# A change to a kernel

A Trainium2 kernel in Tile for eight cores. Each change is traced through the code before it is run; then its result is given, and at the end why.

## The inputs

From the reference program:

~~~python
D_MODEL = 1024
BATCH = 1
SEQ = 512
DEPTH = 1
GRID_W = 64
N_MEM = 256
HEAD_DIM = 64
MIX_WIDTH = D_MODEL
POOL_WIDTH = MIX_WIDTH // 4
POOL_WINDOWS = (2, 4, 8, 16)
POOL_GROUP = POOL_WIDTH // len(POOL_WINDOWS)
MLSTM_WIDTH = MIX_WIDTH // 4
MLSTM_HEADS = MLSTM_WIDTH // HEAD_DIM
MLSTM_CHUNK = 128
MLSTM_CONV = 5
ATTN_Q_WIDTH = MIX_WIDTH // 2
ATTN_Q_HEADS = ATTN_Q_WIDTH // HEAD_DIM
ATTN_KV_HEADS = ATTN_Q_HEADS // 4
ATTN_KV_WIDTH = ATTN_KV_HEADS * HEAD_DIM
Q_BLOCK = 128
ROPE_THETA = 10000.0
IN_SPLITS = (POOL_WIDTH, MLSTM_WIDTH, MLSTM_WIDTH, MLSTM_WIDTH, MLSTM_WIDTH,
             2 * MLSTM_HEADS, 2 * MLSTM_HEADS, ATTN_Q_WIDTH, ATTN_KV_WIDTH, ATTN_KV_WIDTH)
IN_COLS = sum(IN_SPLITS)
CA_HEADS = 4
CA_WIDTH = D_MODEL // 2
CA_HEAD_DIM = CA_WIDTH // CA_HEADS
N_EXPERTS = 16
EC_CAPACITY_FACTOR = 2
D_FF_EXPERT = 2 * D_MODEL
EPS = 1e-6
kernel_name = 'hybrid_pool_mlstm_gqa_ec_encoder'
F32 = jnp.float32
_drawn_inputs = setup_float32
def setup_float32(seed: int = 0) -> dict:
    key = jax.random.key(0)
    ks = jax.random.split(key, 24)
    nrm = lambda k, shape, scale: jax.random.normal(k, shape, F32) * scale
    gain = lambda k, shape: 1.0 + 0.05 * jax.random.normal(k, shape, F32)
    gate_b = jnp.concatenate([nrm(ks[7], (DEPTH, 2 * MLSTM_HEADS), 0.1),
                              3.0 + nrm(ks[8], (DEPTH, 2 * MLSTM_HEADS), 0.5)], axis=-1)
    return {
        'x': nrm(ks[0], (BATCH, SEQ, D_MODEL), 1.0),
        'mem': nrm(ks[1], (BATCH, N_MEM, D_MODEL), 1.0),
        'norm_mix_g': gain(ks[2], (DEPTH, D_MODEL)),
        'w_in': nrm(ks[3], (DEPTH, D_MODEL, IN_COLS), D_MODEL ** -0.5),
        'pool_w': nrm(ks[4], (DEPTH, len(POOL_WINDOWS), POOL_GROUP, POOL_GROUP), POOL_GROUP ** -0.5),
        'pool_scale': gain(ks[5], (DEPTH, POOL_WIDTH)),
        'mlstm_conv_w': nrm(ks[6], (DEPTH, MLSTM_CONV, 2 * MLSTM_WIDTH), MLSTM_CONV ** -0.5),
        'mlstm_gate_b': gate_b,
        'mlstm_norm_g': gain(ks[9], (DEPTH, MLSTM_WIDTH)),
        'q_norm_g': gain(ks[10], (DEPTH, HEAD_DIM)),
        'k_norm_g': gain(ks[11], (DEPTH, HEAD_DIM)),
        'w_out': nrm(ks[12], (DEPTH, MIX_WIDTH, D_MODEL), MIX_WIDTH ** -0.5),
        'norm_mem_g': gain(ks[13], (DEPTH, D_MODEL)),
        'ca_wq': nrm(ks[14], (DEPTH, D_MODEL, CA_WIDTH), D_MODEL ** -0.5),
        'ca_wkv': nrm(ks[15], (DEPTH, D_MODEL, 2 * CA_WIDTH), D_MODEL ** -0.5),
        'ca_wo': nrm(ks[16], (DEPTH, CA_WIDTH, D_MODEL), CA_WIDTH ** -0.5),
        'norm_ffn_g': gain(ks[17], (DEPTH, D_MODEL)),
        'router_w': nrm(ks[18], (DEPTH, D_MODEL, N_EXPERTS), D_MODEL ** -0.5),
        'expert_w_gu': nrm(ks[19], (DEPTH, N_EXPERTS, D_MODEL, 2 * D_FF_EXPERT), D_MODEL ** -0.5),
        'expert_w_down': nrm(ks[20], (DEPTH, N_EXPERTS, D_FF_EXPERT, D_MODEL), D_FF_EXPERT ** -0.5),
        'final_norm_g': gain(ks[21], (D_MODEL,)),
    }
def setup_float32(seed=0):
    import zlib
    import numpy as np
    out = dict(_drawn_inputs(seed))
    spreads = {}
    factors = {'mlstm_norm_g': 3.432,
     'q_norm_g': 8.0,
     'k_norm_g': 8.0,
     'norm_mem_g': 5.399,
     'norm_ffn_g': 3.335}
    for name, (base, spread) in spreads.items():
        noise = np.random.default_rng([zlib.crc32(name.encode()), seed]).standard_normal(out[name].shape)
        drawn = base * np.exp(spread * noise) if base else spread * noise
        out[name] = jnp.asarray(drawn.astype(out[name].dtype))
    for name, factor in factors.items():
        out[name] = (out[name] * factor).astype(out[name].dtype)
    return out
def setup_inputs():
    return {k: jnp.asarray(v).astype(jnp.bfloat16) for k, v in setup_float32(0).items()}
~~~

## The kernel

This version passes the check below. Parts that the changes do not touch are left out, as marked.

~~~python
import math
import numpy as np
import ml_dtypes
import concourse.bass as bass
from concourse import mybir
AF = mybir.ActivationFunctionType
ALU = mybir.AluOpType
BF = mybir.dt.bfloat16
F32 = mybir.dt.float32
X = mybir.AxisListType.X
EPS = 1e-6
G8 = [list(range(8))]
NB1 = 7
NB2 = 7
NB3 = 3
def input_shard_spec():
    ax = ("core_a", "core_b", "hbm")
    return {
        "expert_w_gu": (None, ax, None, None),
        "expert_w_down": (None, ax, None, None),
    }
def _tables():
# ... lines 23 to 44 left out
    for r in range(8):
# ... lines 46 to 52 left out
        icnt[r] = (1.0 / (hi - lo))[None, :]
    return consts, rope, pc, icnt
def kernel(tc, ins, outs):
    nc = tc.nc
    v, s, g, te = nc.vector, nc.scalar, nc.gpsimd, nc.tensor
    consts_np, rope_np, pc_np, icnt_np = _tables()
    consts_d = nc.inline_tensor(consts_np)
# ... lines 60 to 66 left out
    w_in = ins["w_in"][0]
    from contextlib import ExitStack
    with ExitStack() as es:
        keep = es.enter_context(tc.sbuf_pool(name="keep", bufs=1))
        kwx = es.enter_context(ExitStack())
        kw = kwx.enter_context(tc.sbuf_pool(name="kw", bufs=1, side="right"))
        wp1 = es.enter_context(tc.sbuf_pool(name="wp1", bufs=1))
        pp = es.enter_context(tc.psum_pool(name="pp", bufs=1))
        def ps1(name, shape=(128, 512), dt=F32):
            return pp.tile(list(shape), dt, name=name, tag="p1", bufs=5)
        def ps3(name, shape=(128, 512), dt=F32):
            return pp.tile(list(shape), dt, name=name, tag="p3", bufs=3)
        ph1 = es.enter_context(ExitStack())
        ee = ph1.enter_context(tc.sbuf_pool(name="ee", bufs=1))
        e1 = ph1.enter_context(tc.sbuf_pool(name="e1", bufs=1))
        s.preload_act_table_set("natural_log_exp_and_others")
        xs_ = ee.tile([128, 4, 1024], BF, name="x_tok", tag="xt")
        cstb = keep.tile([128, 768], BF, name="cstb")
# ... lines 85 to 87 left out
        g8 = e1.tile([8, 128], BF, name="g8")
        s.dma_start(out=g8[:], in_=ins["norm_mix_g"][0].rearrange("(k p) -> k p", p=128))
        s.dma_start(out=cstb[:, 128:768], in_=consts_d[:, 128:768])
        identb = cstb[:, 0:128]
        trib = cstb[:, 384:512]
        def seg(dst, col):
            nc.sync.dma_start(out=dst, in_=w_in[:, col].rearrange("(k p) c -> p k c", p=128))
        def ds(a, n):
            return bass.ds(a, n)
        WC = ee.tile([128, 8, 3, 128], BF, name="WC")
        WV = ee.tile([128, 8, 144], BF, name="WV")
# ... lines 99 to 107 left out
        rope = e1.tile([128, 1024], F32, name="rope")
        ropec = e1.tile([128, 2, 72], F32, name="ropec")
        nc.sync.dma_start(out=ropec[:], in_=rope_d[:, :].rearrange("p (a b) -> p a b", a=2))
        pct = e1.tile([128, 8], F32, name="pct")
        g.dma_start(out=pct[:], in_=pc_d[ds(pid, 1), :, :].rearrange("o p c -> p (o c)"))
        icnt = e1.tile([128, 256], F32, name="icnt")
        g.dma_start(out=icnt[64:128, :], in_=icnt_d[ds(pid, 1), :, :].rearrange("o p c -> p (o c)"))
        g24 = e1.tile([24, 128], BF, name="g24")
        small_b = e1.tile([128, 16], BF, name="small_b")
# ... lines 117 to 124 left out
        mgb = e1.tile([128, 64], BF, name="mgb")
# ... lines 126 to 129 left out
        gb_b = e1.tile([128, 16], BF, name="gb_b")
        g.dma_start(out=gb_b[:], in_=ins["mlstm_gate_b"][0:1, :].to_broadcast([128, 16]))
        pw_b = e1.tile([128, 64], BF, name="pw_b")
        g.dma_start(out=pw_b[64:128, :], in_=ins["pool_w"][0][ds(hh, 1), :, :].rearrange("o c e -> c (o e)"))
        memb = e1.tile([128, 1024], BF, name="memb")
        nc.sync.dma_start(out=memb[:], in_=ins["mem"][0][ds(half * 128, 128), :])
        wkv = e1.tile([128, 8, 256], BF, name="wkv")
        nc.sync.dma_start(out=wkv[:], in_=ins["ca_wkv"][0][:, ds(hh * 256, 256)].rearrange("(k p) c -> p k c", p=128))
        xo = e1.tile([64, 1024], BF, name="xo")
        nc.sync.dma_start(out=xo[:], in_=x_d[ds(pid * 64, 64), :])
        WA = kw.tile([128, 4, 1024], BF, name="WA")
        WB = kw.tile([128, 4, 1024], BF, name="WB")
# ... lines 142 to 145 left out
        WQ = kw.tile([128, 8, 512], BF, name="WQ")
        nc.sync.dma_start(out=WQ[:], in_=ins["ca_wq"][0].rearrange("(k p) c -> p k c", p=128))
        rw_b = keep.tile([128, 8, 16], BF, name="rw_b")
# ... lines 149 to 163 left out
        def slot(i):
            if NB1 + NB2 <= i < NB1 + NB2 + NB3:
                return wp2[1], "w3", NB3
            if i < NB1 or NB1 + NB2 + NB3 <= i < 2 * NB1 + NB2 + NB3:
                return wp1, "w1", NB1
            return wp2[0], "w2", NB2
        def piece(t, src, z, gated=False):
            nh = t.shape[1] // 2
            ins_ = nc.sync.dma_start(out=t[:, z * nh:(z + 1) * nh, :], in_=src[:, z * nh:(z + 1) * nh, :])
            deps = [prev[-3].ins.name] if len(prev) >= 3 else []
            if gated:
                deps += gate_on
            for nm in deps:
                tc.add_manual_dep(ins_.ins, nm, mybir.DependencyInfo(mybir.DependencyClass.Sync, mybir.DependencyReason.DATA), reason="throttle")
            prev.append(ins_)
        def chunk(i):
            kind, e, q = order[i]
            pool, tag, nb = slot(i)
            if kind == "d":
                t = pool.tile([128, 16, 256], BF, name=f"w_{kind}{e}{q}", tag=tag, bufs=nb)
                src = wd_d[e][:, q * 256:(q + 1) * 256].rearrange("(c p) n -> p c n", p=128)
            else:
                t = pool.tile([128, 8, 512], BF, name=f"w_{kind}{e}{q}", tag=tag, bufs=nb)
                off = q * 512 + (2048 if kind == "u" else 0)
                src = gu_d[e][:, off:off + 512].rearrange("(k p) f -> p k f", p=128)
            chunks[order[i]] = t
            return t, src
        def more(n=1, gated=False):
            for _ in range(n):
                i = nld[0]
                if i >= len(order):
                    return
                nld[0] += 1
                if order[i][0] == "d":
                    if order[i][1] == 0:
                        pair = [chunk(i), chunk(i + 1)]
                        for z in range(2):
                            for t, sr in pair:
                                piece(t, sr, z)
                    continue
                t, sr = chunk(i)
                for z in range(2):
                    piece(t, sr, z, gated and z == 1)
                gated = False
        more(NB1)
        identf_t = keep.tile([128, 128], F32, name="identf")
        cst = e1.tile([128, 512], F32, name="cst")
        g.tensor_copy(identf_t[:], cstb[:, 0:128])
        g.tensor_copy(cst[:, 0:256], cstb[:, 128:384])
        g.tensor_copy(cst[:, 256:512], cstb[:, 512:768])
        identf = identf_t[:]
        rotm = cst[:, 0:128]
        blk = cst[:, 128:256]
        tinf = cst[:, 256:384]
        tinb = cst[:, 384:512]
        onesf = keep.tile([128, 128], F32, name="onesf")
        v.memset(onesf[:], 1.0)
        onesb = keep.tile([128, 128], BF, name="onesb")
        v.memset(onesb[:], 1.0)
        epst = keep.tile([128, 1], F32, name="epst")
        v.memset(epst[:], EPS)
        wsrc = e1.tile([128, 512], BF, name="wsrc", tag="P", bufs=4)
        v.memset(wsrc[:], 0.0)
        for i in range(10):
            pw = ps3(f"warm{i}")
            te.matmul(pw[:], lhsT=wsrc[:, 0:128], rhs=wsrc[:], start=True, stop=True)
        gains = keep.tile([128, 4, 8], F32, name="gains")
        pgn = ps1("pgn", (128, 8), BF)
        te.transpose(pgn[:], g8[:], identb[0:8, 0:8])
        v.tensor_copy(gains[:, 0, :], pgn[:])
        small = e1.tile([128, 16], F32, name="small")
        iota64 = keep.tile([128, 64], F32, name="iota64")
        YA = e1.tile([64, 8, 2, 64], BF, name="YA")
        YB = e1.tile([128, 8, 2, 64], BF, name="YB")
        ssq = e1.tile([128, 4], F32, name="ssq")
        xh = ee.tile([128, 8, 512], BF, name="xh")
        xl = ee.tile([128, 8, 512], BF, name="xl")
        g.tensor_copy(small[:], small_b[:])
        g.tensor_single_scalar(small[0:64, 0:1], small[0:64, 0:1], 0.125, ALU.mult)
        qk = e1.tile([128, 516], F32, name="qk")
        g.memset(qk[:, 0:2], 0.0)
        g.memset(qk[:, 514:516], 0.0)
        gbf = e1.tile([128, 16], F32, name="gbf")
        g.tensor_copy(gbf[:], gb_b[:])
        pwf = e1.tile([128, 64], F32, name="pwf")
        g.tensor_copy(pwf[64:128, :], pw_b[64:128, :])
        uo = e1.tile([128, 272], F32, name="uo")
        g.memset(uo[64:128, :], 0.0)
        Gp = e1.tile([128, 4, 2, 32], F32, name="Gp")
        g.memset(Gp[:], 0.0)
        zc = e1.tile([64, 1], F32, name="zc")
        g.memset(zc[:], 0.0)
        mhalf = keep.tile([128, 1], F32, name="mhalf")
        g.memset(mhalf[:], -0.5)
        tiny = keep.tile([128, 1], F32, name="tiny")
        g.memset(tiny[:], 1e-36)
        selt = e1.tile([64, 2, 128], BF, name="selt")
# ... lines 261 to 263 left out
        selc = e1.tile([64, 2], BF, name="selc")
# ... lines 265 to 267 left out
        mkd = e1.tile([128, 2, 2, 256], BF, name="mkd")
# ... lines 269 to 275 left out
        vh = e1.tile([128, 4, 64], BF, name="vh")
        vl = e1.tile([128, 4, 64], BF, name="vl")
        mv = e1.tile([128, 4, 65], F32, name="mv")
# ... lines 279 to 283 left out
        nidb = keep.tile([128, 128], BF, name="nidb")
        g.tensor_single_scalar(nidb[:], identb, -1024.0, ALU.mult)
        g.iota(iota64[:], pattern=[[1, 64]], base=-1024, channel_multiplier=0, allow_small_or_imprecise_dtypes=True)
        half2 = half * 2
        oth2 = 2 - half * 2
        nhalf = 1 - half
        ms1 = es.enter_context(ExitStack())
        ET = mybir.EngineType
        ms1.enter_context(tc.manual_schedule(engines={nc.tensor.engine, nc.vector.engine, nc.scalar.engine}))
        def s5(name, dt=F32):
            return e1.tile([128, 512], dt, name=name, tag="s512", bufs=9)
        def square(i):
            scr = ee.tile([128, 1024], BF, name="sqscr", tag="sqs")
            s.activation(scr[:], xs_[:, i, :], AF.Square, accum_out=ssq[:, i:i + 1])
        square(0)
        square(1)
        for k in range(8):
            pt = (ps1 if k < 5 else ps3)(f"xT{k}", (128, 512), BF)
            for i in range(4):
                te.transpose(pt[:, i * 128:(i + 1) * 128], xs_[:, i, k * 128:(k + 1) * 128], identb)
            s.activation(xh[:, k, :], pt[:], AF.Copy, scale=gains[:, 0, k:k + 1])
            v.scalar_tensor_tensor(xl[:, k, :], pt[:], gains[:, 0, k:k + 1], xh[:, k, :], ALU.mult, ALU.subtract)
        square(2)
        square(3)
        def proj(c, p=None, part=(0, 1)):
            p = p or ps1(f"proj{c}")
            for z in part:
                for k in range(8):
                    te.matmul(p[:], lhsT=WC[:, k, c, :], rhs=(xh, xl)[z][:, k, :], start=(z == 0 and k == 0), stop=(z == 1 and k == 7))
            return p
        p2 = proj(1)
        rcol = e1.tile([128, 4], F32, name="rcol")
        s.activation(rcol[:], ssq[:], AF.Ln, bias=epst[:], scale=1.0 / 1024)
        s.activation(rcol[:], rcol[:], AF.Exp, scale=-0.5)
        m64 = e1.tile([128, 4], BF, name="m64")
        v.tensor_scalar(m64[:], ssq[:], 64 * EPS / 1024, 64 * EPS * EPS, ALU.mult, ALU.add)
        pmb = ps1("pmb")
        for i in range(4):
            te.transpose(pmb[:, i * 128:(i + 1) * 128], rcol[:, i:i + 1].to_broadcast([128, 128]), identf)
        rb = e1.tile([128, 512], F32, name="rb")
        s.copy(rb[:], pmb[:])
# ... lines 325 to 327 left out
        for tp in range(1, 3):
            v.scalar_tensor_tensor(cv[:], qk[:, tp:tp + 512], small[:, 1 + tp:2 + tp], cv[:], ALU.mult, ALU.add)
        pvs = [ps3(f"pv{z}", (128, 2, 256)) for z in range(2)]
        vall = e1.tile([128, 4, 144], F32, name="vall")
        for i in range(4):
# ... lines 333 to 337 left out
        def vsc(z):
            v.tensor_tensor(vall[:, 2 * z:2 * z + 2, :], pvs[z][:, :, 0:144], rcol[:, 2 * z:2 * z + 2].unsqueeze(2).to_broadcast([128, 2, 144]), ALU.mult)
# ... lines 340 to 343 left out
        v.tensor_scalar_max(sg[:], cv[:], -80.0)
        s.activation(sg[:], sg[:], AF.Exp, scale=-1.0)
        s.activation(sg[:], sg[:], AF.Ln, bias=onesf[:, 0:1])
        vsc(1)
        G16 = e1.tile([128, 4, 16], F32, name="G16")
        v.tensor_tensor(G16[:], vall[:, :, 128:144], gbf[:].unsqueeze(1).to_broadcast([128, 4, 16]), ALU.add)
        Gs4 = e1.tile([128, 4, 4], F32, name="Gs4")
        v.tensor_copy(Gs4[:].unsqueeze(3), G16[:].rearrange("p i (a b) -> p i a b", b=4)[:, :, :, ds(hh, 1)])
        ab = e1.tile([128, 4, 2], F32, name="ab")
        s.activation(ab[:], Gs4[:, :, 2:4], AF.Abs)
        s.activation(ab[:], ab[:], AF.Exp, scale=-1.0)
        s.activation(ab[:], ab[:], AF.Ln, bias=onesf[:, 0:1])
        s.activation(sg[:], sg[:], AF.Exp, scale=-1.0)
        lf = e1.tile([128, 2, 4], F32, name="lf")
        v.scalar_tensor_tensor(lf[:].rearrange("p d i -> p i d"), Gs4[:, :, 2:4], 0.0, ab[:], ALU.min, ALU.subtract)
        lfs = e1.tile([128, 2, 5], F32, name="lfs")
# ... lines 360 to 368 left out
        MK = e1.tile([128, 512], BF, name="MK")
        MQ = e1.tile([128, 256], BF, name="MQ")
        MQL = e1.tile([128, 256], BF, name="MQL")
        p1 = ps1("proj0")
        pF = ps1("pF", (128, 2, 4))
        for n in range(16):
            if n == 13:
                te.matmul(pF[:, 0, :], lhsT=tinf, rhs=lf[:, 0, :], start=True, stop=False)
                te.matmul(pF[:, 1, :], lhsT=tinb, rhs=lf[:, 1, :], start=False, stop=False)
                te.matmul(pF[:, 0, :], lhsT=onesf[:], rhs=lfs[:, 0, 0:4], start=False, stop=False)
                te.matmul(pF[:, 1, :], lhsT=onesf[:], rhs=lfs[:, 1, 1:5], start=False, stop=True)
            te.matmul(p1[:], lhsT=WC[:, n % 8, 0, :], rhs=(xh, xl)[n // 8][:, n % 8, :], start=(n == 0), stop=(n == 15))
        v.tensor_tensor(Gp[:, :, :, 0], Gs4[:, :, 0:2], pF[:].rearrange("p d i -> p i d"), ALU.subtract)
        sq1 = s5("sq1")
        s.activation(sq1[:], p1[:], AF.Square)
        a1 = s5("a1")
        s.activation(a1[:], p1[:], AF.Copy, scale=small[:, 0:1])
        t1 = s5("t1")
        g.tensor_tensor(t1[:], a1[:], rope[:, 0:512], ALU.mult)
# ... lines 388 to 394 left out
        KVs = e1.tile([128, 256], F32, name="KVs")
        pg = ps1("pg", (64, 512))
        for i in range(4):
            te.transpose(pg[:, i * 128:(i + 1) * 128], Gp[:, i, :, :].rearrange("p a b -> p (a b)"), identf)
        Mr = e1.tile([64, 512], F32, name="Mr", tag="s512", bufs=9)
        v.tensor_tensor_scan(Mr[0:32, :], zc[0:32, 0:1].to_broadcast([32, 512]), pg[0:32, :], 0.0, ALU.max, ALU.max)
        v.tensor_tensor_scan(Mr[32:64, ::-1], zc[32:64, 0:1].to_broadcast([32, 512]), pg[32:64, ::-1], 0.0, ALU.max, ALU.max)
        MOb = e1.tile([64, 256], BF, name="MOb")
        v.tensor_copy(MOb[:], Mr[0:64, ds(half * 256, 256)])
        Fo = e1.tile([128, 2, 2], F32, name="Fo")
        v.tensor_copy(Fo[:], pF[:, :, ds(half2, 2)].rearrange("p d i -> p i d"))
        Gg = e1.tile([128, 3, 2], F32, name="Gg")
# ... lines 407 to 410 left out
        for i in range(4):
            te.matmul(pss[:, i * 128:(i + 1) * 128], lhsT=m64[:, i:i + 1].to_broadcast([128, 128]), rhs=identb, start=(i == 0), stop=False)
        te.matmul(pss[:], lhsT=blk, rhs=sq1[:], start=False, stop=True)
        rs1 = s5("rs1")
        s.activation(rs1[:], pss[:], AF.Ln, scale=1.0 / 64)
        s.activation(rs1[:], rs1[:], AF.Exp, scale=-0.5)
        pra = ps1("pra")
        te.matmul(pra[:], lhsT=rotm, rhs=a1[:], start=True, stop=True)
        pmt = ps1("pmt", (128, 8, 128), BF)
        memT = e1.tile([128, 8, 128], BF, name="memT", tag="s512", bufs=9)
        for k in range(8):
            te.transpose(pmt[:, k, :], memb[:, k * 128:(k + 1) * 128], identb)
        s.copy(memT[:], pmt[:])
        t2 = s5("t2")
# ... lines 425 to 428 left out
        QQ = e1.tile([128, 512], BF, name="QQ")
        KK = e1.tile([128, 512], BF, name="KK")
        QL = e1.tile([128, 512], BF, name="QL")
        mvr = MOb[:].unsqueeze(1).to_broadcast([64, 2, 256])
        pA = []
        for gi, sel in enumerate((selt[:, 0, :], selt[:, 1, :], selt[:, ds(nhalf, 1), :].rearrange("p o c -> p (o c)"))):
            p = ps1(f"parg{gi}", (128, 2, 256))
            te.matmul(p[:], lhsT=sel, rhs=mvr, start=True, stop=(gi == 2))
            if gi < 2:
                te.matmul(p[:], lhsT=identb, rhs=mkd[:, gi], start=False, stop=True)
            pA.append(p)
        hp = slice(64, 128)
# ... lines 441 to 447 left out
        for z in range(2):
            for jj in range(2):
                js = slice(z * 256 + jj * 128, z * 256 + jj * 128 + 128)
                te.matmul(pSs[z][:, jj, :], lhsT=MK[:, js], rhs=MQ[:], start=True, stop=False)
                te.matmul(pSs[z][:, jj, :], lhsT=MK[64:128, js], rhs=MQL[64:128, :], start=False, stop=True)
        late = ee.tile([128, 4, 2, 256], F32, name="late", tag="xt")
        argt = [late[:, d] for d in range(3)]
        def exparg(d):
            for j in range(2):
                s.activation(argt[d][:, j, :], pA[d][:, j, :], AF.Exp, bias=Gg[:, d, j:j + 1])
        nmx = [e1.tile([128, 1], F32, name=f"nmx{i}") for i in range(4)]
        rsm = [e1.tile([128, 1], F32, name=f"rsm{i}") for i in range(4)]
        Ps_ = [None] * 4
        def score(i):
            sc = ps3(f"sc{i}")
            te.matmul(sc[:], lhsT=QQ[:, i * 128:(i + 1) * 128], rhs=KK[:], start=True, stop=False)
            te.matmul(sc[:], lhsT=QL[64:128, i * 128:(i + 1) * 128], rhs=KK[64:128, :], start=False, stop=True)
            return sc
        def softm(i, sc):
            v.tensor_reduce(nmx[i][:], sc[:], X, ALU.max, negate=True)
            P = e1.tile([128, 512], BF, name=f"P{i}", tag="P", bufs=4)
            s.activation(P[:], sc[:], AF.Exp, bias=nmx[i][:], accum_out=rsm[i][:])
            Ps_[i] = P
        def psc_(i):
            v.reciprocal(rsm[i][:], rsm[i][:])
            v.tensor_single_scalar(Ps_[i][:], Ps_[i][:], rsm[i][:], ALU.mult)
        def amul(d):
            v.tensor_tensor(argt[d], argt[d], pSs[d // 2][:], ALU.mult)
# ... lines 476 to 492 left out
        def pvm(d, blocks, j0, dsl, first=False, last=False):
            for n, (qb, jj) in enumerate(blocks):
                te.matmul(pO[:, qb, dsl, :], lhsT=argt[d][:, jj, qb * 128:(qb + 1) * 128], rhs=mv[:, ds(j0 + jj, 1), :].rearrange("p o c -> p (o c)"),
                          start=(first and n == 0), stop=(last and n == len(blocks) - 1))
# ... lines 497 to 504 left out
        fm = e1.tile([128, 2, 2], F32, name="fm")
# ... lines 506 to 508 left out
        PP = e1.tile([128, 4, 272], F32, name="PP")
        pl = e1.tile([128, 256], F32, name="pl")
# ... lines 511 to 516 left out
        PT = e1.tile([128, 4, 512], BF, name="PT")
        pkv = ps1("pkv", (128, 2, 256))
        pav = ps1("pav", (64, 512))
        def ptr(i):
            ptp = ps3(f"ptp{i}", (128, 4, 128), BF)
            for j in range(4):
                te.transpose(ptp[:, j, :], Ps_[i][:, j * 128:(j + 1) * 128], identb)
            (s.copy if i % 2 == 0 else v.tensor_copy)(PT[:, :, i * 128:(i + 1) * 128], ptp[:])
        def pvi(i):
            n = 0
            for VV in (vh, vl):
                for j in range(4):
                    te.matmul(pav[:, i * 128:(i + 1) * 128], lhsT=VV[:, j, :], rhs=PT[:, j, i * 128:(i + 1) * 128], start=(n == 0), stop=(n == 7))
                    n += 1
# ... lines 531 to 533 left out
        rd = e1.tile([128, 2, 2], F32, name="rd")
# ... lines 535 to 537 left out
        hs = e1.tile([128, 2, 2, 64], F32, name="hs")
        v.tensor_tensor(hs[:], pO[:, :, :, 0:64], rd[:].unsqueeze(3).to_broadcast([128, 2, 2, 64]), ALU.mult)
        hsum = e1.tile([128, 2, 64], F32, name="hsum")
        v.tensor_tensor(hsum[:], hs[:, :, 0, :], hs[:, :, 1, :], ALU.add)
        ptr(1)
        hsq = e1.tile([128, 2, 64], F32, name="hsq")
        hss = e1.tile([128, 2], F32, name="hss")
# ... lines 545 to 554 left out
        gate = e1.tile([128, 2, 64], F32, name="gate")
        v.tensor_tensor(gate[:], po[:, :, 0:64], rcol[:, ds(half2, 2)].unsqueeze(2).to_broadcast([128, 2, 64]), ALU.mult)
        v.tensor_scalar_max(gate[:], gate[:], -80.0)
        s.activation(gate[:], gate[:], AF.Exp, scale=-1.0)
        s.activation(gate[:], gate[:], AF.Ln, bias=onesf[:, 0:1])
        s.activation(gate[:], gate[:], AF.Exp, scale=-1.0)
        s.activation(hss[:], hss[:], AF.Ln, bias=epst[:], scale=1.0 / 64)
        s.activation(hss[:], hss[:], AF.Exp, scale=-0.5)
        ptr(2)
        ptr(3)
# ... lines 565 to 568 left out
        yt = e1.tile([128, 2, 2, 64], BF, name="yt")
# ... lines 570 to 572 left out
        def yaw(z):
            zs = slice(4 * z, 4 * z + 4)
            pz = pav[:, z * 256:(z + 1) * 256].rearrange("p (S t) -> p S t", S=4)
            s.copy(YA[:, zs, 0, :], pz)
            v.tensor_tensor(YA[:, zs, 1, :], pz, YA[:, zs, 0, :], ALU.subtract)
        yaw(0)
        ppl = ps1("ppl", (128, 256))
        te.matmul(ppl[hp, :], lhsT=pwf[hp, :], rhs=pl[hp, :], start=True, stop=True)
        ypl = e1.tile([128, 4, 64], F32, name="ypl")
        s.activation(ypl[hp], ppl[hp, :].rearrange("p (S t) -> p S t", S=4), AF.Copy, scale=small[hp, 6:7])
        s.copy(YB[hp, ds(half * 4, 4), 0, :], ypl[hp])
        v.tensor_tensor(YB[hp, ds(half * 4, 4), 1, :], ypl[hp], YB[hp, ds(half * 4, 4), 0, :], ALU.subtract)
        pyt = ps1("pyt", (64, 2, 256), BF)
        for hl in range(2):
            for qb in range(2):
                te.transpose(pyt[:, hl, qb * 128:(qb + 1) * 128], yt[:, hl, qb], identb)
        v.tensor_copy(YB[0:64, ds(half * 4, 4), :, :], pyt[:].rearrange("p a (S t) -> p S a t", S=4))
        pvi(2)
# ... lines 591 to 598 left out
        KVg = keep.tile([128, 8, 256], F32, name="KVg")
        RA = keep.tile([128, 4, 128], BF, name="RA")
        RB = keep.tile([128, 8, 128], BF, name="RB")
# ... lines 602 to 608 left out
        xoT = keep.tile([128, 8, 64], F32, name="xoT")
        pxo = ps1("pxo", (128, 8, 64), BF)
        for k in range(8):
            te.transpose(pxo[:, k, :], xo[:, k * 128:(k + 1) * 128], identb[0:64, 0:64])
        v.tensor_copy(xoT[:], pxo[:])
        pgn2 = ps1("pgn2", (128, 24), BF)
        te.transpose(pgn2[:], g24[:], identb[0:24, 0:24])
        v.tensor_copy(gains[:, 1:4, :], pgn2[:].rearrange("p (a b) -> p a b", a=3))
        ms1.close()
        ph1.close()
        wp2[0] = es.enter_context(tc.sbuf_pool(name="wp2", bufs=1, reuse_waits="tile"))
        keep2 = es.enter_context(tc.sbuf_pool(name="keep2", bufs=1, reuse_waits="tile"))
        WO = keep2.tile([128, 4, 1024], BF, name="WO")
        more(3)
        nc.sync.dma_start(out=WO[:], in_=ins["ca_wo"][0].rearrange("(h p) n -> p h n", p=128))
        more(NB2 - 4)
        ph2 = es.enter_context(ExitStack())
        e2 = ph2.enter_context(tc.sbuf_pool(name="e2", bufs=1, reuse_waits="tile"))
        ms2 = es.enter_context(ExitStack())
        ms2.enter_context(tc.manual_schedule(engines={nc.tensor.engine, nc.vector.engine, nc.scalar.engine}))
        Vh = e2.tile([128, 4, 256], BF, name="Vh")
        Vl = e2.tile([128, 4, 256], BF, name="Vl")
# ... lines 631 to 633 left out
        RBs = e2.tile([128, 4, 128], BF, name="RBs")
        hv = (slice(0, 4), slice(4, 8))
        px1 = [ps3(f"px1{z}", (128, 4, 64)) for z in range(2)]
        v.tensor_tensor(RBs[:], RB[:, 0:4, :], RB[:, 4:8, :], ALU.add)
        for W, Rr, first in ((WB, RBs, True), (WA, RA, False)):
            for z in range(2):
                for m in range(4):
                    n = 0
                    for j in range(4):
                        for hl in range(2):
                            te.matmul(px1[z][:, m, :], lhsT=W[:, j, (4 * z + m) * 128:(4 * z + m + 1) * 128], rhs=Rr[:, j, hl * 64:(hl + 1) * 64],
                                      start=(first and n == 0 and m == 0), stop=(not first and n == 7 and m == 3))
                            n += 1
        def gb(i, z):
            return gains[:, i, hv[z]].unsqueeze(2).to_broadcast([128, 4, 64])
        x1T = [e2.tile([128, 4, 64], F32, name=f"x1T{z}") for z in range(2)]
        hg = [e2.tile([128, 4, 64], F32, name=f"hg{z}") for z in range(2)]
        hgh = [e2.tile([128, 4, 64], BF, name=f"hgh{z}") for z in range(2)]
        hgl = [e2.tile([128, 4, 64], BF, name=f"hgl{z}") for z in range(2)]
        sq2 = [e2.tile([128, 4, 64], BF, name=f"sq2{z}") for z in range(2)]
# ... lines 654 to 662 left out
        for z, hl in ((0, hgh), (0, hgl), (1, hgh), (1, hgl)):
            for h in range(4):
                for k in range(4):
                    te.matmul(pq[:, h, :], lhsT=WQ[:, 4 * z + k, h * 128:(h + 1) * 128], rhs=hl[z][:, k, :], start=(n == 0 and h == 0 and k == 0), stop=(n == 3 and k == 3 and h == 3))
            n += 1
        kwx.close()
        wp2[1] = es.enter_context(tc.sbuf_pool(name="wp3", bufs=1, side="right", reuse_waits="tile"))
        def rstd_mm(sqs, nm):
            p = ps1(f"pst_{nm}", (64, 1))
            for k in range(8):
                te.matmul(p[:], lhsT=sqs[k // 4][:, k % 4, :], rhs=onesb[:, 0:1], start=(k == 0), stop=(k == 7))
            return p
        def rstd_act(p, nm):
            r = e2.tile([64, 1], F32, name=f"r_{nm}")
            s.activation(r[:], p[:], AF.Ln, bias=epst[0:64, :], scale=1.0 / 1024)
            s.activation(r[:], r[:], AF.Exp, scale=-0.5)
            return r
        pr2 = rstd_mm(sq2, "n2")
        cq = e2.tile([128, 4, 64], F32, name="cq")
# ... lines 682 to 684 left out
        r2s = e2.tile([64, 1], F32, name="r2s")
        v.tensor_single_scalar(r2s[:], r2[:], 128 ** -0.5, ALU.mult)
        def warm(n, pw):
            for _ in range(n):
                te.matmul(pw[:], lhsT=identb, rhs=WO[:, 0, 0:512], start=True, stop=True)
        psc = [ps1(f"psc{z}", (64, 256)) for z in range(4)]
        nmc = [e2.tile([64, 1], F32, name=f"nmc{h}") for h in range(4)]
        rsc = [e2.tile([64, 1], F32, name=f"rsc{h}") for h in range(4)]
        Pc = [e2.tile([64, 256], BF, name=f"Pc{h}") for h in range(4)]
        wmA = ps3("wmA")
        pct_ = ps3("pcT", (128, 8, 64), BF)
        PcT = e2.tile([128, 8, 64], BF, name="PcT")
        for h in range(4):
            for mh in range(2):
                te.matmul(psc[h][:, mh * 128:(mh + 1) * 128], lhsT=cq[:, h, :], rhs=KVg[:, mh * 4 + h // 2, (h % 2) * 128:(h % 2) * 128 + 128], start=True, stop=True)
        for h in range(4):
            v.tensor_reduce(nmc[h][:], psc[h][:], X, ALU.max, negate=True)
            v.tensor_single_scalar(nmc[h][:], nmc[h][:], r2s[:], ALU.mult)
            s.activation(Pc[h][:], psc[h][:], AF.Exp, bias=nmc[h][:], scale=r2s[:], accum_out=rsc[h][:])
        for h in range(4):
            v.reciprocal(rsc[h][:], rsc[h][:])
            v.tensor_single_scalar(Pc[h][:], Pc[h][:], rsc[h][:], ALU.mult)
            for mh in range(2):
                te.transpose(pct_[:, mh * 4 + h, :], Pc[h][:, mh * 128:(mh + 1) * 128], identb[0:64, 0:64])
            warm(1, wmA)
        v.tensor_copy(PcT[:], pct_[:])
# ... lines 711 to 718 left out
        oh = e2.tile([128, 4, 64], BF, name="oh")
        ol = e2.tile([128, 4, 64], BF, name="ol")
        v.tensor_copy(oh[:], pco[:])
        v.tensor_tensor(ol[:], pco[:], oh[:], ALU.subtract)
        px2 = [ps3(f"px2{z}", (128, 4, 64)) for z in range(2)]
        x2T = keep2.tile([128, 8, 64], F32, name="x2T")
        h3 = [e2.tile([128, 4, 64], F32, name=f"h3{z}") for z in range(2)]
        sq3 = [e2.tile([128, 4, 64], BF, name=f"sq3{z}") for z in range(2)]
        h3h = [e2.tile([128, 4, 64], BF, name=f"h3h{z}") for z in range(2)]
        h3l = [e2.tile([128, 4, 64], BF, name=f"h3l{z}") for z in range(2)]
        for z in range(2):
            for hl in (oh, ol):
                for m in range(4):
                    for h in range(4):
                        te.matmul(px2[z][:, m, :], lhsT=WO[:, h, (4 * z + m) * 128:(4 * z + m + 1) * 128], rhs=hl[:, h, :],
                                  start=(hl is oh and m == 0 and h == 0), stop=(hl is ol and m == 3 and h == 3))
        for z in range(2):
            v.tensor_tensor(x2T[:, hv[z], :], px2[z][:], x1T[z][:], ALU.add)
# ... lines 737 to 742 left out
        def rmm(z, hl, n):
            for k in range(4):
                te.matmul(plg[:], lhsT=hl[z][:, k, :], rhs=rw_b[:, 4 * z + k, :], start=(n == 0 and k == 0), stop=(n == 3 and k == 3))
        rmm(0, h3h, 0)
        rmm(0, h3l, 1)
        for k in range(4):
            te.transpose(ph3[0][:, k, :], h3h[0][:, k, :], identb)
        rmm(1, h3h, 2)
        rmm(1, h3l, 3)
        pr3 = rstd_mm(sq3, "n3")
        for k in range(4):
            te.transpose(ph3[1][:, k, :], h3h[1][:, k, :], identb)
        r3 = rstd_act(pr3, "n3")
        lmx = e2.tile([64, 1], F32, name="lmx")
        lsm = e2.tile([64, 1], F32, name="lsm")
        v.tensor_reduce(lmx[:], plg[:], X, ALU.max, negate=True)
        v.tensor_single_scalar(lmx[:], lmx[:], r3[:], ALU.mult)
        aff = e2.tile([64, 16], F32, name="aff")
        s.activation(aff[:], plg[:], AF.Exp, bias=lmx[:], scale=r3[:], accum_out=lsm[:])
        v.reciprocal(lsm[:], lsm[:])
        v.tensor_single_scalar(aff[:], aff[:], lsm[:], ALU.mult)
        H3 = e2.tile([64, 1024], BF, name="H3")
        s.activation(H3[:, 0:512], ph3[0][:].rearrange("p k d -> p (k d)"), AF.Copy, scale=r3[:])
        h3i = v.tensor_single_scalar(H3[:, 512:1024], ph3[1][:].rearrange("p k d -> p (k d)"), r3[:], ALU.mult)
        AG = keep2.tile([128, 4, 16], F32, name="AG")
        HG = keep2.tile([128, 4, 1024], BF, name="HG", tag="HG")
        with tc.collective(replica_groups=G8, shared_outs=[AG[:], HG[:]], sems=2) as cc:
            ia = cc.remote_dma_broadcast_einops(AG[:], aff[:], remote_sem=cc.sems[0], repeat="R (p j) e -> S (R p) j e", sizes={"j": 4})
            ib = cc.remote_dma_broadcast_einops(HG[:], H3[:], remote_sem=cc.sems[1], repeat="R (p j) e -> S (R p) j e", sizes={"j": 4})
            cc.wait_inc(cc.sems[0], ia, acquire=[AG[:]])
            cc.wait_inc(cc.sems[1], ib, acquire=[HG[:]])
        gate_on.append(h3i.ins.name)
        more(1, gated=True)
        more(NB3)
        ac = e2.tile([128, 4, 2], F32, name="ac")
        v.tensor_copy(ac[:], AG[:, :, ds(pid * 2, 2)])
        nac = e2.tile([128, 4, 2], F32, name="nac")
        v.tensor_single_scalar(nac[:], ac[:], -1.0, ALU.mult)
        wmB = ps3("wmB")
        warm(8, wmB)
        pab = [ps1(f"pab{e}") for e in range(2)]
        for e in range(2):
            for j in range(4):
                te.transpose(pab[e][:, j * 128:(j + 1) * 128], ac[:, j, e:e + 1].to_broadcast([128, 128]), identf)
        cntv = e2.tile([128, 4], F32, name="cntv")
        cnts = e2.tile([128, 4], F32, name="cnts")
        warm(10, wmB)
        for j in range(4):
            sc0 = e2.tile([128, 512], BF, name=f"cs0{j}", tag="cs0", bufs=2)
            v.tensor_scalar(sc0[:], pab[0][:], ac[:, j, 0:1], 0.0, ALU.is_gt, ALU.add, accum_out=cntv[:, j:j + 1])
            sc1 = e2.tile([128, 512], BF, name=f"cs1{j}", tag="cs1", bufs=2)
            s.activation(sc1[:], pab[1][:], AF.Sign, bias=nac[:, j, 1:2], accum_out=cnts[:, j:j + 1])
        mskb = e2.tile([128, 4, 2], BF, name="mskb")
# ... lines 796 to 798 left out
        psl = ps1("psl", (128, 8))
        te.matmul(psl[:, 0:8], lhsT=trib, rhs=mb, start=True, stop=False)
        te.matmul(psl[:, 0:8], lhsT=nidb[:], rhs=mb, start=False, stop=False)
        te.matmul(psl[:, 2:8], lhsT=onesb[:], rhs=mb[:, 0:6], start=False, stop=False)
        te.matmul(psl[:, 4:8], lhsT=onesb[:], rhs=mb[:, 0:4], start=False, stop=False)
        te.matmul(psl[:, 6:8], lhsT=onesb[:], rhs=mb[:, 0:2], start=False, stop=True)
        Ps = [e2.tile([128, 4, 64], BF, name=f"Ps{z}") for z in range(2)]
        for z in range(2):
            v.tensor_tensor(Ps[z][:], iota64[:].unsqueeze(1).to_broadcast([128, 4, 64]), psl[:, 4 * z:4 * z + 4].unsqueeze(2).to_broadcast([128, 4, 64]), ALU.is_equal)
        xe = keep2.tile([128, 8, 128], BF, name="xe")
        pxs = [ps3(f"pxs{kk}", (128, 4, 128)) for kk in range(2)]
        def disp(kk, j):
            for k in range(4):
                te.matmul(pxs[kk][:, k, :], lhsT=HG[:, j, (4 * kk + k) * 128:(4 * kk + k + 1) * 128],
                          rhs=Ps[j // 2][:, 2 * (j % 2):2 * (j % 2) + 2, :].rearrange("p e s -> p (e s)"),
                          start=(j == 0 and k == 0), stop=(j == 3 and k == 3))
        for j in range(4):
            disp(0, j)
# ... lines 817 to 820 left out
        v.tensor_copy(xe[:, 4:6], pxs[1][:, 0:2])
        s.copy(xe[:, 6:8], pxs[1][:, 2:4])
        Pg = e2.tile([128, 8, 64], BF, name="Pg")
        for z in range(2):
            g.tensor_tensor(Pg[:, 4 * z:4 * z + 4], Ps[z][:], ac[:, 2 * z:2 * z + 2, :].rearrange("p j e -> p (j e)").unsqueeze(2).to_broadcast([128, 4, 64]), ALU.mult)
        ms2.close()
        Gs = keep2.tile([128, 8, 16, 4], BF, name="Gs")
        def scatter_matrix():
            pgs = ps1("pgs", (128, 4, 128), BF)
            for j in range(4):
                te.transpose(pgs[:, j, :], Pg[:, 2 * j:2 * j + 2, :].rearrange("p e s -> p (e s)"), identb)
            for j in range(4):
                v.tensor_copy(Gs[:, :, :, j], pgs[:, j, :].rearrange("p (S q) -> p S q", S=8))
        scatter_matrix()
        ph2.close()
        e3 = es.enter_context(tc.sbuf_pool(name="e3", bufs=1, reuse_waits="tile"))
        act = [e3.tile([128, 16, 64], BF, name=f"act{e}") for e in range(2)]
        for e in range(2):
            for q in range(4):
                wg, wu = chunks[("g", e, q)], chunks[("u", e, q)]
                pgu = ps1(f"pgu{e}{q}", (128, 2, 4, 64))
                for z, w in ((0, wg), (1, wu)):
                    for c in range(4):
                        for k in range(8):
                            te.matmul(pgu[:, z, c, :], lhsT=w[:, k, c * 128:(c + 1) * 128], rhs=xe[:, k, e * 64:(e + 1) * 64], start=(k == 0), stop=(k == 7))
                    more()
                sl_ = e3.tile([128, 4, 64], F32, name="silu", tag="silu", bufs=2)
                s.activation(sl_[:], pgu[:, 0], AF.Silu)
                v.tensor_tensor(act[e][:, q * 4:(q + 1) * 4, :], sl_[:], pgu[:, 1], ALU.mult)
        s.preload_act_table_set("natural_log_exp_and_others")
        x3g = e3.tile([128, 8, 64], F32, name="x3g")
        sq4 = e3.tile([128, 8, 64], BF, name="sq4")
        p4 = ps3("p4", (64, 1))
        pf = [ps3(f"pf{z}", (64, 4, 128)) for z in range(2)]
        HGw = xe[:].rearrange("p k c -> p (k c)")[:, 0:512]
        Gsf = Gs[:].rearrange("p S q j -> p S (q j)")
        RPs = {}
        pys = {}
        def down(q, zs=(0, 1)):
            if 0 in zs:
                pys[q] = ps1(f"py{q}", (128, 256))
            py = pys[q]
            for z in zs:
                for c in range(8 * z, 8 * z + 8):
                    for e in range(2):
                        te.matmul(py[e * 64:(e + 1) * 64, :], lhsT=act[e][:, c, :], rhs=chunks[("d", e, q)][:, c, :],
                                  start=(c == 0), stop=(c == 15), tile_position=(0, e * 64))
        def send(q):
            more(2)
            py = pys[q]
            ysb = e3.tile([128, 256], BF, name=f"ysb{q}", tag="ysb", bufs=2)
            v.tensor_copy(ysb[:, 0:128], py[:, 0:128])
            s.copy(ysb[:, 128:256], py[:, 128:256])
            PO = e3.tile([128, 8, 2, 64], BF, name=f"PO{q}", tag="PO", bufs=2)
            for z in range(2):
                pc_ = ps1(f"pc{q}{z}", (128, 8, 64))
                te.matmul(pc_[:], lhsT=ysb[:, z * 128:(z + 1) * 128], rhs=Gsf, start=True, stop=True)
                (v.tensor_copy if z == 0 else s.copy)(PO[:, :, z, :], pc_[:])
            RP = e3.tile([128, 8, 128], BF, name=f"RP{q}")
            with tc.collective(replica_groups=G8, shared_outs=[RP[:]], sems=1) as cc:
                inc = cc.remote_dma_broadcast_einops(RP[:], PO[:].rearrange("p S m t -> p S (m t)"), remote_sem=cc.sems[0], rearrange="R P S F -> S P R F")
                cc.wait_inc(cc.sems[0], inc, acquire=[RP[:]])
            RPs[q] = RP
        wmC = ps3("wmC")
        def busy(n):
            for _ in range(n):
                te.matmul(wmC[:], lhsT=identb, rhs=HGw, start=True, stop=True)
        def combine(q):
            pm = ps1(f"pm{q}", (128, 2, 64))
            for r in range(8):
                te.matmul(pm[:].rearrange("p a b -> p (a b)"), lhsT=identb, rhs=RPs[q][:, r, :], start=(r == 0), stop=(r == 7))
            sl2 = slice(2 * q, 2 * q + 2)
            x3 = e3.tile([128, 2, 64], F32, name=f"x3{q}", tag="x3", bufs=2)
            v.tensor_tensor(x3[:], pm[:], x2T[:, sl2, :], ALU.add)
            s.activation(sq4[:, sl2, :], x3[:], AF.Square)
            v.tensor_tensor(x3g[:, sl2, :], x3[:], gains[:, 3, sl2].unsqueeze(2).to_broadcast([128, 2, 64]), ALU.mult)
            for k in range(2 * q, 2 * q + 2):
                te.matmul(p4[:], lhsT=sq4[:, k, :], rhs=onesb[:, 0:1], start=(k == 0), stop=(k == 7))
            for k in range(2 * q, 2 * q + 2):
                te.transpose(pf[k // 4][:, k % 4, :], x3g[:, k, :], identf)
        down(0)
        send(0)
        down(1)
        send(1)
        busy(6)
        down(2, (0,))
        combine(0)
        busy(4)
        down(2, (1,))
        send(2)
        down(3, (0,))
        combine(1)
        busy(4)
        down(3, (1,))
        send(3)
        combine(2)
        combine(3)
        r4 = e3.tile([64, 1], F32, name="r4")
        s.activation(r4[:], p4[:], AF.Ln, bias=epst[0:64, :], scale=1.0 / 1024)
        s.activation(r4[:], r4[:], AF.Exp, scale=-0.5)
        FO = [e3.tile([64, 256], BF, name=f"FO{z}") for z in range(4)]
        for z in (0, 2, 1, 3):
            sf = pf[z // 2][:, 2 * (z % 2):2 * (z % 2) + 2, :].rearrange("p k d -> p (k d)")
            if z < 2:
                s.activation(FO[z][:], sf, AF.Copy, scale=r4[:])
            else:
                v.tensor_single_scalar(FO[z][:], sf, r4[:], ALU.mult)
        zo = (0, 2, 1, 3)
        FG = [e3.tile([128, 4, 256], BF, name=f"FG{z}") for z in range(4)]
        with tc.collective(replica_groups=G8, shared_outs=[f[:] for f in FG], sems=4) as cc:
            incs = [cc.remote_dma_broadcast_einops(FG[z][:], FO[z][:], remote_sem=cc.sems[z], repeat="R (p j) e -> S (R p) j e", sizes={"j": 4})
                    for z in zo]
            for i, z in enumerate(zo):
                cc.wait_inc(cc.sems[z], incs[i], acquire=[FG[z][:]])
        for i, z in enumerate(zo):
            (nc.sync, s)[i % 2].dma_start(out=outs[0][0].rearrange("(q j) d -> q j d", j=4)[:, :, z * 256:(z + 1) * 256], in_=FG[z][:])
~~~

## The check

Each version is built for the chip and then run in the instruction-level simulator with its race detector on. The run must end, and the outputs must be finite and agree with the reference within bounds. A version can fail by a data race, a semaphore race, a deadlock, NaN or inf, wrong values, a read of memory that it has not written, or a refusal by the build. The simulator fills memory that was never written with NaN and refuses most reads of bytes that still belong to an earlier tile. Tile gives a tile its slot at its first write; tiles of one tag take their slots in the order in which the code first writes them, while other ready work may be reordered; a deadlock over slots is found when the kernel is built.

## Change 1, to the kernel above

~~~diff
--- before.py
+++ after.py
@@ -203,7 +203,7 @@
                     continue
                 t, sr = chunk(i)
                 for z in range(2):
-                    piece(t, sr, z, gated and z == 1)
+                    piece(t, sr, z, gated)
                 gated = False
         more(NB1)
         identf_t = keep.tile([128, 128], F32, name="identf")
@@ -772,8 +772,8 @@
             cc.wait_inc(cc.sems[0], ia, acquire=[AG[:]])
             cc.wait_inc(cc.sems[1], ib, acquire=[HG[:]])
         gate_on.append(h3i.ins.name)
-        more(1, gated=True)
-        more(NB3)
+        more(1)
+        more(NB3, gated=True)
         ac = e2.tile([128, 4, 2], F32, name="ac")
         v.tensor_copy(ac[:], AG[:, :, ds(pid * 2, 2)])
         nac = e2.tile([128, 4, 2], F32, name="nac")
@@ -833,6 +833,8 @@
                 v.tensor_copy(Gs[:, :, :, j], pgs[:, j, :].rearrange("p (S q) -> p S q", S=8))
         scatter_matrix()
         ph2.close()
+        ms3 = es.enter_context(ExitStack())
+        ms3.enter_context(tc.manual_schedule(engines={nc.tensor.engine, nc.vector.engine, nc.scalar.engine}))
         e3 = es.enter_context(tc.sbuf_pool(name="e3", bufs=1, reuse_waits="tile"))
         act = [e3.tile([128, 16, 64], BF, name=f"act{e}") for e in range(2)]
         for e in range(2):
@@ -848,10 +850,10 @@
                 s.activation(sl_[:], pgu[:, 0], AF.Silu)
                 v.tensor_tensor(act[e][:, q * 4:(q + 1) * 4, :], sl_[:], pgu[:, 1], ALU.mult)
         s.preload_act_table_set("natural_log_exp_and_others")
-        x3g = e3.tile([128, 8, 64], F32, name="x3g")
+        x3g = e3.tile([128, 8, 64], BF, name="x3g")
         sq4 = e3.tile([128, 8, 64], BF, name="sq4")
         p4 = ps3("p4", (64, 1))
-        pf = [ps3(f"pf{z}", (64, 4, 128)) for z in range(2)]
+        pf = ps3("pf", (64, 8, 128), BF)
         HGw = xe[:].rearrange("p k c -> p (k c)")[:, 0:512]
         Gsf = Gs[:].rearrange("p S q j -> p S (q j)")
         RPs = {}
@@ -885,7 +887,11 @@
         def busy(n):
             for _ in range(n):
                 te.matmul(wmC[:], lhsT=identb, rhs=HGw, start=True, stop=True)
-        def combine(q):
+        FO = [e3.tile([64, 256], BF, name=f"FO{z}") for z in range(4)]
+        FG = [e3.tile([128, 4, 256], BF, name=f"FG{z}") for z in range(4)]
+        def pq_(q):
+            return pf[:, 2 * q:2 * q + 2, :].rearrange("p k d -> p (k d)")
+        def combine_a(q):
             pm = ps1(f"pm{q}", (128, 2, 64))
             for r in range(8):
                 te.matmul(pm[:].rearrange("p a b -> p (a b)"), lhsT=identb, rhs=RPs[q][:, r, :], start=(r == 0), stop=(r == 7))
@@ -894,39 +900,40 @@
             v.tensor_tensor(x3[:], pm[:], x2T[:, sl2, :], ALU.add)
             s.activation(sq4[:, sl2, :], x3[:], AF.Square)
             v.tensor_tensor(x3g[:, sl2, :], x3[:], gains[:, 3, sl2].unsqueeze(2).to_broadcast([128, 2, 64]), ALU.mult)
+        def combine_b(q):
             for k in range(2 * q, 2 * q + 2):
                 te.matmul(p4[:], lhsT=sq4[:, k, :], rhs=onesb[:, 0:1], start=(k == 0), stop=(k == 7))
             for k in range(2 * q, 2 * q + 2):
-                te.transpose(pf[k // 4][:, k % 4, :], x3g[:, k, :], identf)
+                te.transpose(pf[:, k, :], x3g[:, k, :], identb)
         down(0)
         send(0)
         down(1)
         send(1)
-        busy(6)
+        busy(3)
         down(2, (0,))
-        combine(0)
-        busy(4)
+        combine_a(0)
         down(2, (1,))
         send(2)
+        combine_b(0)
+        combine_a(1)
         down(3, (0,))
-        combine(1)
-        busy(4)
+        combine_b(1)
         down(3, (1,))
         send(3)
-        combine(2)
-        combine(3)
+        combine_a(2)
+        combine_b(2)
+        busy(6)
+        combine_a(3)
+        combine_b(3)
         r4 = e3.tile([64, 1], F32, name="r4")
         s.activation(r4[:], p4[:], AF.Ln, bias=epst[0:64, :], scale=1.0 / 1024)
         s.activation(r4[:], r4[:], AF.Exp, scale=-0.5)
-        FO = [e3.tile([64, 256], BF, name=f"FO{z}") for z in range(4)]
-        for z in (0, 2, 1, 3):
-            sf = pf[z // 2][:, 2 * (z % 2):2 * (z % 2) + 2, :].rearrange("p k d -> p (k d)")
+        zo = (0, 2, 1, 3)
+        for z in zo:
             if z < 2:
-                s.activation(FO[z][:], sf, AF.Copy, scale=r4[:])
+                s.activation(FO[z][:], pq_(z), AF.Copy, scale=r4[:])
             else:
-                v.tensor_single_scalar(FO[z][:], sf, r4[:], ALU.mult)
-        zo = (0, 2, 1, 3)
-        FG = [e3.tile([128, 4, 256], BF, name=f"FG{z}") for z in range(4)]
+                v.tensor_single_scalar(FO[z][:], pq_(z), r4[:], ALU.mult)
         with tc.collective(replica_groups=G8, shared_outs=[f[:] for f in FG], sems=4) as cc:
             incs = [cc.remote_dma_broadcast_einops(FG[z][:], FO[z][:], remote_sem=cc.sems[z], repeat="R (p j) e -> S (R p) j e", sizes={"j": 4})
                     for z in zo]
~~~

### Trace

1. The hunks, in order.
 - `piece(t, sr, z, gated)`: both halves of a gated chunk wait on `gate_on`.
 - `more(1)` then `more(NB3, gated=True)`: the gate moves from one chunk index to the next (tags w2, w3).
 - `ms3` is entered before pool `e3`: the tensor, vector and scalar engines keep code order from there to the end.
 - `x3g` becomes BF; `pf` becomes one p3 tile `(64, 8, 128)` BF in place of two F32 tiles.
 - `FO`, `FG` are created earlier; `pq_` slices `pf`; `combine` is split into `combine_a` and `combine_b`, and the transposes use `identb`.
 - The order of down, send, combine and busy calls changes; `FO` reads `pq_(z)`.

2. Which chunks are gated? The list `order` is in left-out lines. By the printed loops, 16 g/u chunks and 8 d chunks make 24, which agrees with `2 * NB1 + NB2 + NB3` = 24. `more(NB1)` loads 0 to 6; `more(3)` loads 7 to 9; `more(NB2 - 4)` loads 10 to 12. So `more(1)` now loads 13 ungated, the seventh w2 slot. `more(3, gated=True)` takes 14, 15 and 16. Chunk 14 goes to w3, with both pieces depending on `h3i`; then `gated = False`, so 15 gets no `gate_on` dependency of its own, though its second piece has chunk 14's first as `prev[-3]`. Chunk 16, if it is the first "d", is loaded with 17.

3. Can the gate close a cycle? `h3i` is the Vector write of `H3[:, 512:1024]`, traced before the chunk and dependent on `ph3[1]` and `r3`. Neither needs any weight chunk from the loop. The extra dependency therefore points backwards only. The other dependency, `prev[-3]`, names an earlier DMA. Chunk 13 without its gate only starts sooner, into a w2 slot no other chunk has used.

4. Can slots of w1 deadlock under code order? Chunks 17 to 23 reuse the w1 slots of 0 to 6. The expert loop calls `more()` 16 times: 17 is a no-op, 18, 20 and 22 load pairs, 24 returns. A d chunk waits for the tensor engine's matmuls on an early g/u chunk. Those matmuls read only `w` and `xe`, never a d chunk. On the sync queue chunks 14 and 15 are traced ahead of the pair 16/17, so a wait for the slot of 0 does not stand before a load that the loop needs. `down` is after the loop. No cycle.

5. Does entering `ms3` before `e3` upset contexts? `es` unwinds last in first out: `e3` closes, then `ms3`. Pool opening and closing inside such a region already appear here in `kwx.close()` and `wp3` under `ms2`, and this region has the same three engines. Tile still supplies all waits.

6. Between `ms2.close()` and `ms3` stand the `pgs` transposes and copies. `pgs` is first written before `pgu00` in tag p1 and needs only `Pg`, from GpSimd. Its release needs only the four Vector copies into `Gs`, which depend on nothing in the loop.

7. Tag p3, three slots. First writes now: `wmC` in `busy(3)`, then `p4` and `pf` in `combine_b(0)`. That is exactly three tiles, kept to the end. The earlier p3 tiles `wmB`, `pxs0` and `pxs1` have their last accesses before the expert loop. The old version had a fourth tile, `pf1`, which took the slot of `wmC`; here the later `busy(6)` may still use `wmC` because no fourth tile exists.

8. Tag p1, five slots. The order of first writes from `down(2, (0,))` on is py2, pm0, pc20, pc21, pm1, py3, pc30, pc31, pm2, pm3. At pc20 the live ones are py2 (its readers are the `ysb` copies before the pc matmuls) and pm0 (read by Vector in `combine_a(0)`). At py3 the older ones, pc20, pc21 and pm1, have readers earlier in code order on Vector and Scalar. The last trip, pm3, follows pm2, whose reader precedes it. Every slot is freed by earlier instructions.

9. Could the strict order hang across engines or cores? Tensor runs `combine_a(0)`, waiting on `RPs[0]`, between the halves of `down(2)`. `RPs[0]` needs every core's `send(0)`, which is earlier on every core. `combine_a(1)` needs `send(1)`, also earlier; `combine_a(3)` follows `send(3)`. `PO2` needs the slot of `PO0`, released after its remote send; `ysb2` needs the pc matmuls of `ysb0`. All edges point backwards.

10. Data of the split. `combine_a(q)` writes `sq4[:, sl2]` and `x3g[:, sl2]`; `combine_b(q)` reads the same k = 2q, 2q+1. Each call order has a before b: 0, 1, 2, 3. `p4` starts at k = 0 in `combine_b(0)` and stops at k = 7 in `combine_b(3)`, in a bank of its own, so transposes into `pf` cannot clear its written bits.

11. Is the new transpose legal? `x3g` BF with `identb` BF into `pf` BF: the Trainium skill's PSUM page says a transpose writes the input dtype. `pf` is 8 × 128 × 2 = 2048 bytes, one bank. That page also warns that 2-byte transposes write word pairs and clear the bank's bits. Each output is a contiguous run of 128 elements starting at a multiple of 256 bytes, so every pair is aligned; clearing bits costs nothing, since no group accumulates in `pf` and data stays.

12. Do Scalar and Vector now collide on `pf`? Before, z < 2 read `pf[0]` on Scalar and z ≥ 2 read `pf[1]` on Vector, two banks. Now all four reads are in one bank and quadrants 0 and 1. The PSUM page says even two reads collide there. They are accesses to one Tile tile, and Tile serializes same-bank accesses by two engines within a tensor; `ysb`'s two halves read `py` the same way. The cost is time only.

13. `pq_(q)` gives `pf[:, 2q:2q+2, :]`, 256 columns, matching the old `pf[z // 2]` slices: z = 3 was k = 6, 7, and still is. `FO` and `FG` moved only in creation; first writes remain after `r4` and in the collective.

14. Activation tables: the preload stays after the last Silu in code order, now fixed on Scalar; Copy, Square, Ln and Exp follow it as before.

15. Values: `x3g` is rounded to BF once more before the final scaling, at most about 2^-9 relative, comparable with the rounding of the BF output itself. Routing lies upstream and is untouched, and `sq4` still comes from F32 `x3`. The `x3g` tile shrinks by 1 KiB per partition, so space does not grow.

16. Nothing found fails on every schedule. The riskiest new access is the shared `pf` bank read by two engines, closed by Tile's ordering within the tile `pf`; next is the added rounding in `x3g`, which should stay within bounds. The forecast is a pass, with residual doubt over a hidden rule of the manual schedule.

Verdict before the run: it passes the check (chance of passing: 85 in 100).

### Result

The version passed the check.

## Why change 1 passed

A near version deadlocked:

~~~text
concourse.bass_interp.DeadlockException: Deadlock detected!
Tile pf1_2085 (needed by I-2339, InstMatmult from kernel.py::907) is waiting for a slot of tag 'p3' of pool 'pp' (bufs=3); all of that tag's slots are held by p4_2083, pf0_2084, wmC_2086.
If the tiles on a line above must be live at the same time, raise bufs= for their tag or give some of them another tag.
Core 0, ins I-2340, InstMatmult from kernel.py::907 deadlocked waiting for instruction I-2339, InstMatmult from kernel.py::907 to start in instruction I-2340
Core 0, ins I-2341, InstMatmult from kernel.py::889 deadlocked waiting for instruction I-2340, InstMatmult from kernel.py::907 to start in instruction I-2341
[cut]
~~~

From that version to this one:

~~~diff
--- before.py
+++ after.py
@@ -851,8 +851,8 @@
                 v.tensor_tensor(act[e][:, q * 4:(q + 1) * 4, :], sl_[:], pgu[:, 1], ALU.mult)
         s.preload_act_table_set("natural_log_exp_and_others")
-        x3g = e3.tile([128, 8, 64], F32, name="x3g")
+        x3g = e3.tile([128, 8, 64], BF, name="x3g")
         sq4 = e3.tile([128, 8, 64], BF, name="sq4")
         p4 = ps3("p4", (64, 1))
-        pf = [ps3(f"pf{z}", (64, 4, 128)) for z in range(2)]
+        pf = ps3("pf", (64, 8, 128), BF)
         HGw = xe[:].rearrange("p k c -> p (k c)")[:, 0:512]
         Gsf = Gs[:].rearrange("p S q j -> p S (q j)")
@@ -891,5 +891,5 @@
         FG = [e3.tile([128, 4, 256], BF, name=f"FG{z}") for z in range(4)]
         def pq_(q):
-            return pf[q // 2][:, 2 * (q % 2):2 * (q % 2) + 2, :].rearrange("p k d -> p (k d)")
+            return pf[:, 2 * q:2 * q + 2, :].rearrange("p k d -> p (k d)")
         def combine_a(q):
             pm = ps1(f"pm{q}", (128, 2, 64))
@@ -905,5 +905,5 @@
                 te.matmul(p4[:], lhsT=sq4[:, k, :], rhs=onesb[:, 0:1], start=(k == 0), stop=(k == 7))
             for k in range(2 * q, 2 * q + 2):
-                te.transpose(pf[k // 4][:, k % 4, :], x3g[:, k, :], identf)
+                te.transpose(pf[:, k, :], x3g[:, k, :], identb)
         down(0)
         send(0)
~~~

The place most likely to break is tag `p3`, with `bufs=3`, once `busy(6)` moved behind `combine_b(2)`. After the expert loop `wmC` is first written in `busy(3)`, and `p4` and the transposes' output in `combine_b(0)`. `busy(6)` writes `wmC` again, so its slot is held past `combine_b(2)`; `p4` is held until the Ln that makes `r4`, and the transposed output until the final scaling.

The line that keeps it right is `pf = ps3("pf", (64, 8, 128), BF)`: one tile of 8 × 128 × 2 = 2048 bytes, one bank, so three tiles for three slots. BF needs `x3g` in BF and `identb` in the transpose.

The near version kept `pf = [ps3(f"pf{z}", (64, 4, 128)) for z in range(2)]`, which with `p4` and `wmC` makes four tiles of the tag. Its transpose into `pf[k // 4]` first reaches `pf1` at k = 4, in `combine_b(2)`. The message says so: `pf1_2085` waits while `p4_2083`, `pf0_2084` and `wmC_2086` hold every slot. I-2341, from line 889, the matmul in `busy`, is the first of `busy(6)` and stands behind that transpose on the tensor engine, so `wmC` is never released.

The deciding rule, from the message: a tile whose tag has all slots held waits, and tiles live together need as many slots.

The trace in hindsight. The forecast was right, and step 7 decided it: three `p3` tiles kept to the end, with `busy(6)` still using `wmC`. The near version's message bears out that count.

One figure is false. Step 15 bounds the rounding to BF at about 2^-9 relative; BF keeps eight significant bits, so the error of rounding to nearest reaches about 2^-8. The conclusion stands, since the BF output is rounded by as much.

Step 4's list, "18, 20 and 22 load pairs", holds if the d chunks stand last in `order`, which step 2 states as a condition. The branch `if order[i][1] == 0` tests the expert field and loads `chunk(i + 1)` with it, and `down` reads all eight d chunks, so each one of expert 1 must directly follow one of expert 0.

The pass settles the doubts over `ms3`, slots and rounding for the checker; two engines reading `pf` on a chip is not run.

To carry over. When a matmul that reuses a scratch PSUM tile is moved later under a fixed engine order, count the tiles of its tag that are live together at each first write against `bufs`.
